# A change to a kernel

A Trainium2 kernel in Tile for eight cores. Each change is traced through the code before it is run; then its result is given, and at the end why.

## The inputs

From the reference program:

~~~python
D_MODEL = 2048
BATCH = 1
SEQ = 256
DEPTH = 2
HEAD_DIM = 128
ROT_DIM = HEAD_DIM // 4
ROPE_THETA = 500000.0
NORM_EPS = 1e-6
DIL_GROUPS = ((128, 1), (512, 4), (2048, 16))
A_SLOTS = D_MODEL // 512
A_HEADS = A_SLOTS * len(DIL_GROUPS)
A_WIDTH = A_SLOTS * HEAD_DIM
B_Q_HEADS = D_MODEL // 256
B_KV_HEADS = B_Q_HEADS // 4
B_HALF_WINDOW = 128
B_WIDTH = B_Q_HEADS * HEAD_DIM
C_HEADS = D_MODEL // 256
C_DK = 128
C_DV = 128
C_WIDTH = C_HEADS * C_DV
C_CHUNK = 64
N_BRANCHES = 3
SPLIT_SIZES = (
    3 * A_HEADS * HEAD_DIM,
    A_WIDTH,
    B_Q_HEADS * HEAD_DIM,
    B_KV_HEADS * HEAD_DIM,
    B_KV_HEADS * HEAD_DIM,
    B_WIDTH,
    C_HEADS * C_DK,
    C_HEADS * C_DK,
    C_HEADS * C_DK,
    C_HEADS * C_DV,
    C_WIDTH,
    N_BRANCHES * D_MODEL,
)
IN_COLS = sum(SPLIT_SIZES)
kernel_name = "hybrid_dilated_window_hgrn2_encoder"
_drawn_inputs = setup_float32
def setup_float32(seed: int = 0) -> dict:
    key = jax.random.key(0)
    ks = jax.random.split(key, 12)
    f32 = jnp.float32
    def dense(k, shape, fan_in):
        return jax.random.normal(k, shape, f32) * (fan_in ** -0.5)
    return {
        "x": jax.random.normal(ks[0], (BATCH, SEQ, D_MODEL), f32),
        "pre_norm": 1.0 + 0.05 * jax.random.normal(ks[1], (DEPTH, D_MODEL), f32),
        "post_norm": 1.0 + 0.05 * jax.random.normal(ks[2], (DEPTH, D_MODEL), f32),
        "w_in": dense(ks[3], (DEPTH, D_MODEL, IN_COLS), D_MODEL),
        "sink_logits": 0.5 * jax.random.normal(ks[4], (DEPTH, B_Q_HEADS), f32),
        "hgrn_lower_bounds": 0.5 * jax.random.normal(ks[5], (DEPTH, C_HEADS * C_DK), f32),
        "hgrn_norm": 1.0 + 0.05 * jax.random.normal(ks[6], (DEPTH, C_WIDTH), f32),
        "w_branch_a": dense(ks[7], (DEPTH, A_WIDTH, D_MODEL), A_WIDTH),
        "w_branch_b": dense(ks[8], (DEPTH, B_WIDTH, D_MODEL), B_WIDTH),
        "w_branch_c": dense(ks[9], (DEPTH, C_WIDTH, D_MODEL), C_WIDTH),
        "w_out": dense(ks[10], (DEPTH, D_MODEL, D_MODEL), D_MODEL),
    }
def setup_float32(seed=0):
    import zlib
    import numpy as np
    out = dict(_drawn_inputs(seed))
    spreads = {}
    factors = {'sink_logits': 8.0}
    for name, (base, spread) in spreads.items():
        noise = np.random.default_rng([zlib.crc32(name.encode()), seed]).standard_normal(out[name].shape)
        drawn = base * np.exp(spread * noise) if base else spread * noise
        out[name] = __import__('jax').numpy.asarray(drawn.astype(out[name].dtype))
    for name, factor in factors.items():
        out[name] = (out[name] * factor).astype(out[name].dtype)
    return out
def setup_inputs():
    return {k: jnp.asarray(v).astype(jnp.bfloat16) for k, v in setup_float32(0).items()}
~~~

## The kernel

This version passes the check below. Parts that the changes do not touch are left out, as marked.

~~~python
from contextlib import ExitStack
import numpy as np
import ml_dtypes
import concourse.bass as bass
from concourse import mybir
BF = mybir.dt.bfloat16
F32 = mybir.dt.float32
ACT = mybir.ActivationFunctionType
OP = mybir.AluOpType
AX = mybir.AxisListType
CORES = ("core_a", "core_b", "hbm")
GROUPS = [list(range(8))]
S = 256
D = 2048
EPS = 1e-6
SCALE = 128 ** -0.5
NEG = -1e30
FLOOR = 3e-5
C_BASE, KV_BASE = 7680, 6144
MERGE = 12800
def input_shard_spec():
    return {
        "x": (None, CORES, None),
        "w_branch_a": (None, None, CORES),
        "w_branch_b": (None, None, CORES),
        "w_branch_c": (None, None, CORES),
        "w_out": (None, CORES, None),
    }
def tables():
    t = np.arange(S)
    inv = 500000.0 ** (-np.arange(0, 32, 2, dtype=np.float32) / 32)
    ang = t[:, None].astype(np.float32) * inv[None, :]
    cos = np.concatenate([np.cos(ang), np.cos(ang)], 1).T
    sin = np.concatenate([-np.sin(ang), np.sin(ang)], 1).T
    n = np.arange(128)
    rope = np.zeros((2, 32, 2, 896), np.float32)
    mask = np.zeros((2, 128, 512), np.float32)
    for e in range(2):
        te = 2 * n + e
        for i, tab in enumerate((cos, sin)):
            rope[e, :, i, 0:640] = np.tile(tab[:, te], (1, 5))
            rope[e, :, i, 640:896] = tab
        mask[e, :, 0:256] = np.where(np.abs(te[:, None] - t[None, :]) <= 64, 0, NEG)
        mask[e, :, 256:384] = np.where((te[:, None] - te[None, :]) % 4 == 0, 0, NEG)
        mask[e, :, 384:512] = np.where((te[:, None] - te[None, :]) % 16 == 0, 0, NEG)
    maskb = np.where(np.abs(t[:, None] - t[None, :]) <= 128, 0, NEG)
    maskb = maskb.reshape(2, 128, 256).transpose(1, 0, 2)
    ident = np.eye(128)
    maskb = maskb.reshape(128, 512)
    p = np.arange(128)
    same = 2.0 * (p[:, None] // 8 == p[None, :] // 8).astype(np.float32)
    i = np.arange(128)
    sel = np.zeros((128, 4, 2, 128), np.uint16)
    s_, t_ = i[:, None], i[None, :]
    d16 = s_ // 16 == t_ // 16
    sel[:, 0] = (d16 & (t_ >= s_))[:, None]
    sel[:, 1] = (~d16 & (t_ > s_))[:, None]
    sel[:, 2] = (d16 & (t_ <= s_))[:, None]
    sel[:, 3] = (~d16 & (t_ < s_))[:, None]
    spans = np.zeros((128, 2, 6, 128), np.float32)
    spans[:, 0, 0] = s_ > t_
    spans[:, 0, 4] = s_ <= t_
    spans[:, 1, 0] = s_ >= t_
    spans[:, 1, 4] = s_ < t_
    for a, L in ((1, 64), (2, 32), (3, 16)):
        pair = s_ // (2 * L) == t_ // (2 * L)
        mid = t_ // (2 * L) * 2 * L + L
        first = t_ < mid
        spans[:, 0, a] = pair & np.where(first, (s_ > t_) & (s_ < mid), (s_ <= t_) & (s_ >= mid))
        spans[:, 1, a] = pair & np.where(first, (s_ >= t_) & (s_ < mid), (s_ < t_) & (s_ >= mid))
    mid = t_ // 16 * 16 + 7
    spans[:, 0, 5] = 1.0 * ((s_ <= t_) & (s_ > mid)) - 1.0 * ((s_ > t_) & (s_ <= mid))
    spans[:, 1, 5] = 1.0 * ((s_ >= t_) & (s_ < mid)) - 1.0 * ((s_ < t_) & (s_ >= mid))
    bf = ml_dtypes.bfloat16
    return (
        rope.astype(bf), mask.astype(bf), ident.astype(bf), maskb.astype(bf), same, sel, spans.astype(bf),
    )
def kernel(tc, ins, outs):
    nc = tc.nc
    pe, dve, act, pool, sp = nc.tensor, nc.vector, nc.scalar, nc.gpsimd, nc.sync
    out = outs[0]
    pid = sp.partition_id()
    hi = sp.snap(pid // 4)
    dhi = dve.snap(dve.partition_id() // 4)
    ahi = act.snap(act.partition_id() // 4)
    phi = pool.snap(pool.partition_id() // 4)
    plo = pe.snap((pe.partition_id() % 2) * 4)
    rope_t, mask_t, ident_t, maskb_t, same_t, sel_t, spans_t = (
        nc.inline_tensor(t, name=f"tab{i}") for i, t in enumerate(tables())
    )
    with ExitStack() as st:
        cp = st.enter_context(tc.sbuf_pool(name="const", bufs=1))
        wp = st.enter_context(tc.sbuf_pool(name="wts", bufs=1))
        hp = st.enter_context(tc.sbuf_pool(name="act", bufs=1))
        pp = st.enter_context(tc.psum_pool(name="psum", bufs=8))
        def ps(tag, shape, dt=F32):
            return pp.tile(shape, dt, tag="ps", name=tag)
        x = cp.tile([128, 2, 256], F32, name="x")
        xb = hp.tile([128, 2, 256], BF, tag="c4", name="xb")
        sp.dma_start(out=xb[:], in_=ins["x"][0].rearrange("(h j) (q f) -> (j q) h f", h=2, q=8))
        neghalf = cp.tile([128, 4], F32, name="neghalf")
        pool.memset(neghalf[:], -0.5)
        same = cp.tile([128, 128], F32, name="same")
        act.dma_start(out=same[:], in_=same_t[:])
        gains = cp.tile([128, 2, 2, 256], BF, name="gains")
        def load_gain(l, i, eng=sp):
            g = ins[("pre_norm", "post_norm")[i]][l : l + 1, :].rearrange("o (q f) -> o q f", q=8)
            eng.dma_start(out=gains[:, l, i, :], in_=g.to_broadcast([16, 8, 256]))
        ident_ = cp.tile([128, 128], BF, name="ident")
        warm = cp.tile([128, 1], F32, name="warm")
        act.activation(warm[:], neghalf[:, 0:1], ACT.Square)
        load_gain(0, 0, act)
        act.dma_start(out=ident_[:], in_=ident_t[:])
        ident = ident_[:]
        maskb = cp.tile([128, 512], BF, name="maskb")
        maska = cp.tile([128, 512], BF, name="maska")
        ropea = cp.tile([32, 2, 896], BF, name="ropea")
        sel = cp.tile([128, 4, 2, 128], mybir.dt.uint16, name="sel")
        spans = cp.tile([128, 2, 6, 128], BF, name="spans")
        lbr = cp.tile([128, 2], BF, name="lbr")
        hgr = cp.tile([128, 2], BF, name="hgr")
        skr = cp.tile([128, 2], BF, name="skr")
        def load_spans():
            sp.dma_start(out=spans[:], in_=spans_t[:])
            sp.dma_start(out=ropea[:], in_=rope_t[bass.ds(hi, 1), :, :, :].rearrange("o p i n -> p (o i) n"))
        def load_masks():
            sp.dma_start(out=sel[:], in_=sel_t[:])
            sp.dma_start(out=maskb[:], in_=maskb_t[:])
            sp.dma_start(out=maska[:], in_=mask_t[bass.ds(hi, 1), :, :].rearrange("o p n -> p (o n)"))
        def load_vectors():
            for l in range(2):
                sp.dma_start(out=lbr[:, l : l + 1], in_=ins["hgrn_lower_bounds"][l, bass.ds(pid * 128, 128)].rearrange("(p o) -> p o", o=1))
                sp.dma_start(out=hgr[:, l : l + 1], in_=ins["hgrn_norm"][l, bass.ds(pid * 128, 128)].rearrange("(p o) -> p o", o=1))
                sp.dma_start(out=skr[:, l : l + 1], in_=ins["sink_logits"][l : l + 1, bass.ds(pid, 1)].to_broadcast([128, 1]))
        z = cp.tile([128, 2, 3, 128], BF, name="z")
        pool.memset(z[:], 0.0)
        coef = cp.tile([128, 2, 2], F32, name="coef")
        sinks = cp.tile([128, 2], F32, name="sinks")
        hgain = cp.tile([128, 2], F32, name="hgain")
        def prep_consts():
            dve.memset(coef[:, 0, :], 0.5)
            d = cp.tile([128, 1], F32, name="lbd")
            dve.tensor_tensor(d[:], lbr[:, 1:2], lbr[:, 0:1], OP.subtract)
            th = cp.tile([128, 1], F32, name="lbt")
            act.activation(th[:], d[:], ACT.Tanh, scale=0.5)
            dve.tensor_scalar(coef[:, 1, 0:1], th[:], -0.25, 0.25, OP.mult, OP.add)
            dve.tensor_scalar(coef[:, 1, 1:2], th[:], 0.25, 0.75, OP.mult, OP.add)
            dve.tensor_copy(sinks[:], skr[:])
            dve.tensor_copy(hgain[:], hgr[:])
        W = [{}, {}]
# ... lines 151 to 157 left out
        for b in range(3):
            col[f"wm{b}"] = sp.snap(pid * 256 + (MERGE + b * D))
        shape = {"w0": (16, 512), "w1": (16, 512), "w2": (16, 512), "wkv": (16, 128)}
        shape.update({f"wm{b}": (16, 256) for b in range(3)})
        shape.update(wa=(4, 256), wb=(8, 256), wc=(8, 256), wo=(2, 2048))
        files = {"wa": "w_branch_a", "wb": "w_branch_b", "wc": "w_branch_c", "wo": "w_out"}
        def load(l, name, step, ks=None, gate=None, ns=None):
            k, n = shape[name]
            if name not in W[l]:
                W[l][name] = wp.tile([128, k, n], BF, tag=name, name=name)
            t = W[l][name]
            lo, hi_ = ks or (0, k)
            na, nb = ns or (0, n)
            if gate is not None:
                dve.tensor_copy(t[0:1, lo:hi_, na : na + 1].rearrange("p k o -> p (k o)"), gate[:, 0 : hi_ - lo])
            v = ins[files[name]][l].rearrange("(k p) n -> p k n", p=128) if name in files else wv[l]
            for i in range(lo, hi_, step):
                c = v[:, i : i + step, :] if name in files else v[:, i : i + step, bass.ds(col[name] + na, nb - na)]
                sp.dma_start(out=t[:, i : i + step, na:nb], in_=c)
        st4 = cp.tile([128, 2, 3, 4], F32, name="st4")
        pool.memset(st4[:], 0.0)
        pool.memset(st4[:, :, 2, 0:2], D * EPS / 8)
        def busy(n):
            t = ps("warm", [128, 256])
            for _ in range(n):
                pe.matmul(t[:], ident, z[:, 0, 0:2, :].rearrange("p a n -> p (a n)"), start=True, stop=True)
        big = hp.tile([128, 4, 8, 256], BF, tag="big", name="big")
        XT = [big[:, 2 * l : 2 * l + 2] for l in range(2)]
        XV = [t.rearrange("p h r (k j) -> p h k r j", k=16) for t in XT]
        XF = [t.rearrange("p h r (k j) -> p k r h j", k=16) for t in XT]
        XK = [t.rearrange("p h r (k j) -> p r h k j", k=16) for t in XT]
        def normed(l, h, r):
            xn = hp.tile([128, 256], BF, tag="xn", bufs=2, name="xn")
            dve.scalar_tensor_tensor(xn[:], x[:, h, :], r, gains[:, l, 0, :], OP.mult, OP.mult)
            return xn
        def send_x(l, h, xn, cc, sem):
            tr = ps("tr", [128, 2, 128], BF)
            for c in range(2):
                pe.transpose(tr[:, c, :], xn[:, c * 128 : (c + 1) * 128], ident)
            send = hp.tile([128, 256], BF, tag="send", bufs=2, name="send")
            sv = send[:].rearrange("p (q c j) -> p c j q", q=8, c=2)
            act.copy(sv, tr[:].rearrange("p c (j q) -> p c j q", q=8))
            inc = cc.remote_dma_broadcast_einops(XT[l][:, h], send[:], remote_sem=cc.sems[sem], repeat="R p f -> S p R f")
            cc.wait_inc(cc.sems[sem], inc, acquire=[XT[l][:, h]])
            return send
        def begin(l):
            w = W[l]
            s_ = [hp.tile([128, 8, 256], BF, tag="s", bufs=2, name=f"s{i}") for i in range(2)]
            pr = {}
            def half_blocks(i, h, ns, ks=range(16)):
                for n in ns:
                    if n % 2 == 0 and 0 in ks:
                        pr[i, h] = ps("proj", [128, 2, 128])
                    for k in ks:
                        pe.matmul(pr[i, h][:, n % 2, :], w[f"w{i}"][:, k, n * 128 : (n + 1) * 128], XV[l][:, h, k], start=k == 0, stop=k == 15)
                    if n % 2 and 15 in ks:
                        half_evac(i, h, n // 2)
            def half_evac(i, h, m):
                sv = s_[i][:].rearrange("p n (s h j) -> p h n s j", h=2, j=16)
                act.copy(sv[:, h, 2 * m : 2 * m + 2], pr[i, h][:].rearrange("p n (s j) -> p n s j", j=16))
                if h == 1:
                    dve.tensor_copy(s_[i][:, 2 * m + 4 : 2 * m + 6, :], s_[i][:, 2 * m : 2 * m + 2, :])
            def chunked(i, hs):
                sv = s_[i][:].rearrange("p n (s h j) -> p h n s j", h=2, j=16)
                t = {(h, n): ps("proj", [128, 128]) for h in hs for n in range(4)}
                for k0 in (0, 8):
                    for h in hs:
                        for k in range(k0, k0 + 8):
                            for n in range(4):
                                pe.matmul(t[h, n][:], w[f"w{i}"][:, k, n * 128 : (n + 1) * 128], XV[l][:, h, k], start=k == 0, stop=k == 15)
                for h in hs:
                    for n in range(4):
                        src = t[h, n][:].rearrange("p (s j) -> p s j", j=16)
                        if n % 2:
                            dve.tensor_copy(sv[:, h, n], src)
                        else:
                            act.copy(sv[:, h, n], src)
                    if h == 1:
                        dve.tensor_copy(s_[i][:, 4:8, :], s_[i][:, 0:4, :])
            def half(i, h):
                half_blocks(i, h, (0, 1, 2, 3))
            def third(m, ns, h=None, ks=range(16)):
                for n in ns:
                    if (m, "r3") not in pr:
                        pr[m, "r3"] = ps("proj", [128, 2, 256])
                    o = (2 * m + n) * 128
                    dst, src = pr[m, "r3"][:, n, :], XF[l]
                    if h is not None:
                        dst, src = dst.rearrange("p (r h j) -> p h r j", h=2, j=16)[:, h], XV[l][:, h]
                    for k in ks:
                        pe.matmul(dst, w["w2"][:, k, o : o + 128], src[:, k], start=k == 0, stop=k == 15)
                return pr[m, "r3"]
            return s_, half_blocks, half, chunked, third
        def layer(l, cc, ev, begun):
# ... lines 252 to 254 left out
            def exchange(i):
                inc = cc.remote_dma_broadcast_einops(
                    r_[i], s_[i][:].rearrange("p s n -> p (s n)"), remote_sem=cc.sems[i], rearrange="R p (S f) -> S p R f"
                )
                cc.wait_inc(cc.sems[i], inc, acquire=[r_[i]])
            pay = hp.tile([128, 640], BF, tag="pay", name="pay")
            def gather(i, lo, hi_):
                src = pay[:, lo:hi_]
                inc = cc.remote_dma_broadcast_einops(ev[i][:], src, remote_sem=cc.sems[4 + i], repeat="R p f -> S p R f")
                cc.wait_inc(cc.sems[4 + i], inc, acquire=[ev[i][:]])
            tm = hp.tile([128, 3, 2, 256], BF, tag="tm", name="tm")
            pm = {}
            def merge(b, h, cs=(0, 1), ks=range(16)):
                if 0 in cs and 0 in ks:
                    pm[b, h] = ps("proj", [128, 2, 128])
                for c in cs:
                    for k in ks:
                        pe.matmul(pm[b, h][:, c, :], w[f"wm{b}"][:, k, c * 128 : (c + 1) * 128], XV[l][:, h, k], start=k == 0, stop=k == 15)
            def merge_gate(b, h):
                act.activation(tm[:, b, :, h * 128 : (h + 1) * 128], pm[b, h][:], ACT.Tanh, scale=0.5)
            def kv_round():
                pk = ps("o", [128, 128])
                xk = XK[l][:, bass.ds(plo, 4), :, :, :].rearrange("p r h k j -> p k r h j")
                for k in range(16):
                    pe.matmul(pk[:], w["wkv"][:, k, :], xk[:, k], start=k == 0, stop=k == 15)
                skv = hp.tile([128, 128], BF, tag="skv", name="skv")
                act.copy(skv[:], pk[:])
                inc = cc.remote_dma_broadcast_einops(RKV[:], skv[:], remote_sem=cc.sems[3], repeat="R p f -> S p R f")
                cc.wait_inc(cc.sems[3], inc, acquire=[RKV[:]])
                return skv
            if l == 0:
                chunked(0, (0, 1))
            else:
                half_round(0, 1)
            exchange(0)
            if l == 0:
                load(l, "w2", 8, gate=s_[0][0:1, 7, 0:16], ns=(0, 256))
                load(l, "wkv", 8)
                load_spans()
                chunked(1, (0,))
            else:
                load(l, "wm0", 8, gate=s_[0][0:1, 7, 0:16])
# ... lines 297 to 299 left out
            c4 = hp.tile([128, 4, 256], BF, tag="c4", name="c4")
            dve.tensor_copy(c4[:], r_[0].rearrange("p (f u) n -> p f u n", u=2)[:, :, bass.ds(dhi, 1), :].rearrange("p f u n -> p f (u n)"))
            f = hp.tile([128, 2, 256], F32, tag="f", name="f")
            act.activation(f[:], c4[:, 1:3, :], ACT.Tanh, scale=0.5)
            thq = hp.tile([128, 256], BF, tag="thq", name="thq")
            act.activation(thq[:], c4[:, 0, :], ACT.Tanh, scale=0.5)
            if l == 1:
                half_blocks(1, 1, (2, 3))
            dve.tensor_scalar(f[:], f[:], coef[:, l, 0:1], coef[:, l, 1:2], OP.mult, OP.add)
            fc = hp.tile([128, 2, 256], F32, tag="fc", name="fc")
            dve.tensor_scalar_max(fc[:], f[:], FLOOR)
            lf = hp.tile([128, 2, 256], BF, tag="lf", name="lf")
# ... lines 312 to 322 left out
            kk = hp.tile([128, 2, 256], BF, tag="kk", name="kk")
            dve.tensor_scalar(kk[:], f[:], -1.0, 1.0, OP.mult, OP.add)
            qc = hp.tile([128, 256], BF, tag="qc", name="qc")
            dve.scalar_tensor_tensor(qc[:], thq[:], 1.0, c4[:, 0, :], OP.add, OP.mult)
            s_.append(hp.tile([128, 8, 256], BF, tag="s", bufs=2, name="s2"))
            pr = {}
            def evac(m):
                act.copy(s_[2][:, 2 * m : 2 * m + 2, :], pr[m][:])
                dve.tensor_copy(s_[2][:, 2 * m + 4 : 2 * m + 6, :], s_[2][:, 2 * m : 2 * m + 2, :])
            if l == 0:
                blocks(0, (0,))
                skv = kv_round()
                load(l, "wm0", 8, gate=skv[0:1, 0:16])
                load_masks()
                load(l, "wm1", 8)
            else:
                blocks(0, (0,), 1)
                blocks(0, (1,), None, range(10))
            trl = ps("tr", [128, 2, 2, 128], BF)
            for d in range(2):
                for c in range(2):
                    pe.transpose(trl[:, d, c, :], lf[:, d, c * 128 : (c + 1) * 128], ident)
            cs = hp.tile([128, 4096], BF, tag="so", name="cs")
            lfT = cs[:, 3584:4096].rearrange("p (d c n) -> p d c n", d=2, c=2)
            dve.tensor_copy(lfT, trl[:])
            pr[0] = blocks(0, (1,), None, range(10 if l else 0, 16))
            el = cs[:, 0:2560].rearrange("p (d a n) -> p d a n", d=2, a=5)
            eqk = cs[:, 2560:3584].rearrange("p (i d n) -> p i d n", i=2, d=2)
            def far_decays(d):
                for c in range(2):
                    e = ps("sc", [128, 4, 128])
                    pe.matmul(e[:].rearrange("p a n -> p (a n)"), lfT[:, d, c, :], spans[:, d, c : c + 4, :].rearrange("p a n -> p (a n)"), start=True, stop=True)
                    act.activation(el[:, d, c : c + 4, c * 128 : (c + 1) * 128], e[:], ACT.Exp)
            def near_decays():
                g = ps("o", [128, 2, 2, 128])
                for d in range(2):
                    for c in range(2):
                        pe.matmul(g[:, d, c, :], lfT[:, d, c, :], spans[:, d, 5, :], start=True, stop=True)
                for i in range(2):
                    act.activation(eqk[:, i], g[:].rearrange("p d c n -> p d (c n)"), ACT.Exp, scale=1.0 - 2.0 * i)
            def decayed(d):
                eng = (dve, pool)[d]
                eng.tensor_tensor(eqk[:, 0, d], eqk[:, 0, d], qc[:], OP.mult)
                eng.tensor_tensor(eqk[:, 1, d], eqk[:, 1, d], kk[:, d, :], OP.mult)
                src = (kk[:, d, :], qc[:]) if d == 0 else (qc[:], kk[:, d, :])
                for c, a in enumerate(src):
                    t = el[:, d, 4 * c, c * 128 : (c + 1) * 128]
                    dve.tensor_tensor(t, t, a[:, c * 128 : (c + 1) * 128], OP.mult)
                for i, L in ((1, 64), (2, 32), (3, 16)):
                    v = lambda t: t.rearrange("p (n u l) -> p u n l", u=2, l=L)
                    for u in range(2):
                        t = v(el[:, d, i, :])[:, u]
                        dve.tensor_tensor(t, t, v(src[u])[:, u], OP.mult)
            def scores(d):
                far = ps("sc", [128, 2, 128])
                near = ps("sc", [128, 2, 128])
                for t in range(2):
                    o = t * 128
                    pe.matmul(near[:, t, :], eqk[:, 1, d, o : o + 128], eqk[:, 0, d, o : o + 128], start=True, stop=True)
                    m = el[:, d, 3, o : o + 128]
                    pe.matmul(far[:, t, :], m, m, start=True, stop=True)
                for i, L in ((2, 32), (1, 64)):
                    for n in range(128 // L):
                        a, b = 2 * L * n, 2 * L * n + L
                        ks, qs = (a, b) if d == 0 else (b, a)
                        dst = far[ks % 128 : ks % 128 + L, a // 128, qs % 128 : qs % 128 + L]
                        pe.matmul(dst, el[:, d, i, ks : ks + L], el[:, d, i, qs : qs + L], start=True, stop=True)
                ends = (el[:, d, 0, 0:128], el[:, d, 4, 128:256])
                end = ps("sc", [128, 128])
                pe.matmul(end[:], ends[d], ends[1 - d], start=True, stop=True)
                return near, far, end
            def select(d, near, far, end):
                dve.copy_predicated(z[:, d, 0:2, :], sel[:, 2 * d], near[:])
                dve.copy_predicated(z[:, d, 0:2, :], sel[:, 2 * d + 1], far[:])
            def swapped(t):
                sw = hp.tile([32, 512], BF, tag="swap", bufs=2, name="swap")
                dve.stream_shuffle(sw[:, 0 : t.shape[-1]], t, [(d + 16) % 32 for d in range(32)])
                return sw
            def rotate(t, cos, sin, u, sw):
                n = t.shape[-1]
                v = lambda a: a.rearrange("p (u n) -> p u n", u=u)
                b = hp.tile([32, 512], BF, tag="rotb", bufs=2, name="rotb")
                pool.tensor_tensor(v(b[:, 0:n]), v(t), cos, OP.mult)
                dve.tensor_tensor(v(sw[:, 0:n]), v(sw[:, 0:n]), sin, OP.mult)
                dve.tensor_tensor(t, sw[:, 0:n], b[:, 0:n], OP.add)
            def half(src, reg=dhi):
                return src.rearrange("p r (n e) -> p r n e", e=2)[:, :, :, bass.ds(reg, 1)].rearrange("p r n e -> p r (n e)")
            def picked(t, n, m, reg):
                return t.rearrange("p (f u) n -> p f u n", u=2)[:, n : n + m, bass.ds(reg, 1), :].rearrange("p f u n -> p f (u n)")
            def operands(t, m):
                v = RKV[:].rearrange("p (q m) n -> p q m n", q=2)[:, bass.ds(phi, 1), m : m + 2, :].rearrange("p q m n -> p (q m) n")
                pool.tensor_copy(t.rearrange("p (m n) -> p m n", m=2), v)
            r2, r3 = r_[1], r_[2]
            rb = hp.tile([128, 512], BF, tag="rb", name="rb")
            vbT = hp.tile([128, 256], BF, tag="vbT", name="vbT")
            ra = hp.tile([128, 896], BF, tag="ra", name="ra")
            far_decays(0)
            near_decays()
            pool.tensor_copy(ra[:, 640:896], r2[:, 3, :])
            dve.tensor_copy(ra[:, 0:384].rearrange("p (r n) -> p r n", r=3), half(r2[:, 0:3, :]))
            dve.tensor_copy(ra[:, 384:640].rearrange("p (r n) -> p r n", r=2), half(r2[:, 4:6, :]))
            pool.tensor_copy(rb[:, 0:256].rearrange("p (o n) -> p o n", o=1), picked(r2, 3, 1, phi))
            operands(rb[:, 256:512], 0)
            nat = [ropea[:, i : i + 1, 640:896].to_broadcast([32, 2, 256]) for i in range(2)]
            parts = [(ra[0:32, o : o + m], ropea[:, 0:1, o : o + m], ropea[:, 1:2, o : o + m], 1) for o, m in ((0, 512), (512, 384))]
            parts.append((rb[0:32, :], nat[0], nat[1], 2))
            sw = [swapped(p[0]) for p in parts[:2]]
            decayed(0)
            blocks(1, (0,))
            evac(0)
            far_decays(1)
            for p, t in zip(parts, sw):
                rotate(*p, t)
            rotate(*parts[2], swapped(parts[2][0]))
            operands(vbT[:], 2)
            z0 = scores(0)
            act.copy(z[:, 0, 2, :], z0[2][:])
            pr[1] = blocks(1, (1,))
            decayed(1)
# ... lines 442 to 444 left out
            if l == 0:
                load(l, "wm2", 8, gate=s_[2][0:1, 7, 0:16])
                load(l, "wb", 8)
                load(l, "wc", 8)
            sb = ps("o", [128, 2, 256])
            for i in range(2):
                pe.matmul(sb[:, i, :], rb[:, i * 128 : (i + 1) * 128], rb[:, 256:512], start=True, stop=True)
            sa = ps("sc", [128, 512])
            for o, n, q, k in ((0, 256, 0, 640), (256, 128, 128, 384), (384, 128, 256, 512)):
                pe.matmul(sa[:, o : o + n], ra[:, q : q + 128], ra[:, k : k + n], start=True, stop=True)
            trv = ps("tr", [128, 2, 2, 128], BF)
            for i in range(2):
                pe.transpose(trv[:, 0, i, :], vbT[:, i * 128 : (i + 1) * 128], ident)
                pe.transpose(trv[:, 1, i, :], c4[:, 3, i * 128 : (i + 1) * 128], ident)
            vbc = hp.tile([128, 2, 2, 128], BF, tag="vbc", name="vbc")
            act.copy(vbc[:], trv[:])
            vb, vc = vbc[:, 0], vbc[:, 1]
            mx = hp.tile([128, 2], F32, tag="mx", name="mx")
            smb = hp.tile([128, 2, 256], F32, tag="f", name="smb")
            for i in range(2):
                dve.tensor_tensor_reduce(
                    smb[:, i, :], sb[:, i, :], maskb[:, i * 256 : i * 256 + 256], SCALE, sinks[:, l : l + 1], OP.add, OP.max, mx[:, i : i + 1]
                )
            nmx = hp.tile([128, 2], F32, tag="nmx", name="nmx")
            dve.tensor_scalar_mul(nmx[:], mx[:], -1.0)
            pbm = hp.tile([128, 2, 256], BF, tag="pbm", name="pbm")
            den = hp.tile([128, 2], F32, tag="den", name="den")
            for i in range(2):
                act.activation(pbm[:, i, :], smb[:, i, :], ACT.Exp, bias=nmx[:, i : i + 1], accum_out=den[:, i : i + 1])
            es = hp.tile([128, 2], F32, tag="es", name="es")
            act.activation(es[:], mx[:], ACT.Exp, bias=sinks[:, l : l + 1], scale=-1.0)
            merge(0, 0, (0,))
            z1 = scores(1)
            merge(0, 0, (1,))
            act.copy(z[:, 1, 2, :], z1[2][:])
            select(1, *z1)
            mxa = hp.tile([128, 1], F32, tag="mxa", name="mxa")
            sma = hp.tile([128, 512], F32, tag="fc", name="sma")
            dve.tensor_tensor_reduce(sma[:], sa[:], maska[:], SCALE, NEG, OP.add, OP.max, mxa[:])
            dve.tensor_scalar_mul(mxa[:], mxa[:], -1.0)
            dve.tensor_tensor(den[:], den[:], es[:], OP.add)
            dve.reciprocal(den[:], den[:])
            for i in range(2):
                dve.tensor_scalar_mul(pbm[:, i, :], pbm[:, i, :], den[:, i : i + 1])
            first8, last8 = range(8), range(8, 16)
            oc = ps("o", [128, 2, 128])
            for t, terms in enumerate((((0, 0, 0), (1, 0, 0), (1, 2, 1)), ((0, 2, 0), (0, 1, 1), (1, 1, 1)))):
                for i, (d, blk, sb_) in enumerate(terms):
                    pe.matmul(oc[:, t, :], z[:, d, blk, :], vc[:, sb_, :], start=i == 0, stop=i == 2)
            ssc = hp.tile([128, 2], F32, tag="ssc", name="ssc")
            junk = hp.tile([128, 256], BF, tag="sq", name="junk")
            for t in range(2):
                act.activation(junk[:, 0:128], oc[:, t, :], ACT.Square, accum_out=ssc[:, t : t + 1])
            msc = hp.tile([128, 2], F32, tag="msc", name="msc")
            dve.tensor_scalar(msc[:], ssc[:], 1.0 / 128, 4 * EPS, OP.mult, OP.add)
            rsc = hp.tile([128, 2], F32, tag="rsc", name="rsc")
            pool.tensor_tensor(rsc[:], msc[:], neghalf[:, 0:2], OP.pow)
            thg = hp.tile([128, 2, 256], BF, tag="thg", name="thg")
            act.activation(thg[:], picked(r3, 2, 2, ahi), ACT.Tanh, scale=0.5)
            va12 = hp.tile([128, 3, 128], BF, tag="va12", name="va12")
# ... lines 505 to 510 left out
            ptb = hp.tile([128, 2, 256], BF, tag="ptb", name="ptb")
            act.copy(ptb[:], trp[:].rearrange("p a b c -> p a (b c)"))
            pa = hp.tile([128, 512], BF, tag="pa", name="pa")
            dna = hp.tile([128, 1], F32, tag="dna", name="dna")
# ... lines 515 to 518 left out
            gbc = hp.tile([128, 2, 256], BF, tag="gbc", name="gbc")
            dve.tensor_tensor(gbc[:], thg[:], picked(r3, 2, 2, dhi), OP.mult)
            on = hp.tile([128, 2, 128], BF, tag="on", name="on")
# ... lines 522 to 537 left out
            va = hp.tile([128, 4, 128], BF, tag="va", name="va")
            act.copy(va[:], trv[:])
            tha = hp.tile([128, 128], BF, tag="tha", name="tha")
# ... lines 541 to 547 left out
            pta = hp.tile([128, 4, 128], BF, tag="pta", name="pta")
            dve.tensor_copy(pta[:], trp[:])
            ga = hp.tile([128, 128], BF, tag="ga", name="ga")
# ... lines 551 to 568 left out
            def rest(b, cs=(0, 1), ks=range(16)):
                merge(b, 1, cs, ks)
                if 1 in cs and 15 in ks:
                    merge_gate(b, 1)
            return tm, rest
        def tail(l, ev, tm, rest, cc, rs, after):
# ... lines 575 to 577 left out
            yT = hp.tile([128, 2, 2, 128], BF, tag="yT", name="yT")
            py = {}
            def products(h, c, bs=(1, 2, 0)):
                cs = slice(c * 128, (c + 1) * 128)
                if 1 in bs:
                    py[h, c] = ps("o", [128, 3, 128])
                for b in bs:
                    wt, n = (("wa", 4), ("wb", 8), ("wc", 8))[b]
                    for i in range(n):
                        src = eva[:, i, h] if b == 0 else evb[:, i, b - 1, h]
                        pe.matmul(py[h, c][:, b, :], w[wt][:, i, cs], src, start=i == 0, stop=i == n - 1)
            yp = {}
            def gated(h, c):
                yp[h, c] = hp.tile([128, 3, 128], F32, tag="yp", bufs=2, name="yp")
                dve.scalar_tensor_tensor(yp[h, c][:], tm[:, :, c, h * 128 : (h + 1) * 128], 1.0, py[h, c][:], OP.add, OP.mult)
            def added(h, c, eng=dve):
                t = yp[h, c]
                eng.tensor_tensor(t[:, 0, :], t[:, 0, :], t[:, 1, :], OP.add)
                eng.tensor_tensor(yT[:, c, h, :], t[:, 0, :], t[:, 2, :], OP.add)
            so = hp.tile([128, 2, 2, 1024], BF, tag="so", name="so")
# ... lines 598 to 669 left out
        def row_sums(l, h, rs, both):
            og = hp.tile([128, 256], F32, tag="og", bufs=2, name="og")
            sq = hp.tile([128, 256], BF, tag="sq", name="sq")
            po = [ps("tr", [128, 128]) for u in range(2)]
            for u in range(2):
                fs = slice(u * 128, (u + 1) * 128)
                for r in range(8):
                    pe.matmul(po[u][:], ident, rs[:, h, u, r, :], start=r == 0, stop=r == 7)
                act.activation(sq[:, fs], po[u][:], ACT.Square, accum_out=st4[:, h, u, 0:1])
                dve.tensor_tensor(og[:, fs], po[u][:], gains[:, l, 1, fs], OP.mult)
                if both:
                    sq3 = hp.tile([128, 128], BF, tag="sq3", bufs=2, name="sq3")
                    dve.scalar_tensor_tensor(sq3[:], x[:, h, fs], 2.0, og[:, fs], OP.mult, OP.mult, accum_out=st4[:, h, u, 2:3])
            if both:
                for u in range(2):
                    fs = slice(u * 128, (u + 1) * 128)
                    act.activation(sq[:, fs], og[:, fs], ACT.Square, accum_out=st4[:, h, u, 3:4])
            return og
        def joined(h, lo, hi_):
            n = hi_ - lo
            tot = ps("sc", [128, 3, 4])
            pe.matmul(tot[:, :, 0:n], same[:], st4[:, h, :, lo:hi_], start=True, stop=True)
            ts = hp.tile([128, 4], F32, tag="ts", bufs=4, name="ts")
            dve.tensor_reduce(ts[:, 0:n], tot[:, :, 0:n].rearrange("p u n -> p n u"), AX.X, OP.add)
            return ts
        def post_scale(h):
            ts = joined(h, 0, 1)
            r = hp.tile([128, 1], F32, tag="rs", bufs=4, name="rs")
            pool.tensor_tensor(r[:], ts[:, 0:1], neghalf[:, 0:1], OP.pow)
            return r
        def next_stats(h):
            return joined(h, 1, 4)
        def next_scale(r, ts):
            t2 = hp.tile([128, 2], F32, tag="t2", bufs=2, name="t2")
            dve.scalar_tensor_tensor(t2[:, 0:1], ts[:, 2:3], r[:], ts[:, 1:2], OP.mult, OP.add)
            dve.scalar_tensor_tensor(t2[:, 1:2], t2[:, 0:1], r[:], ts[:, 0:1], OP.mult, OP.add)
            r2 = hp.tile([128, 1], F32, tag="rs", bufs=4, name="rs")
            pool.tensor_tensor(r2[:], t2[:, 1:2], neghalf[:, 0:1], OP.pow)
            return r2[:]
        def residual(h, og, r):
            dve.scalar_tensor_tensor(x[:, h, :], og[:], r[:], x[:, h, :], OP.mult, OP.add)
        RCV = hp.tile([128, 8, 256], BF, tag="r2", name="r2")
        RKV = hp.tile([128, 8, 128], BF, tag="rkv", name="rkv")
        ev = [hp.tile([128, 8, n], BF, tag=f"ev{n}", name=f"ev{n}") for n in (128, 512)]
# ... lines 714 to 716 left out
        load(0, "w0", 4, (0, 8))
        sq = hp.tile([128, 256], BF, tag="sq", name="sq")
        dve.tensor_copy(x[:], xb[:])
        for h in range(2):
            act.activation(sq[:], xb[:, h, :], ACT.Square, accum_out=st4[:, h, 0, 1:2])
            if h == 0:
                act.mul(gains[:, 0, 0, :], gains[:, 0, 0, :], 64.0)
        xn = []
        for h in range(2):
            tot = ps("sc", [128, 3])
            pe.matmul(tot[:], same[:], st4[:, h, :, 1], start=True, stop=True)
            ts = hp.tile([128, 4], F32, tag="ts", bufs=4, name="ts")
            dve.tensor_reduce(ts[:, 0:1], tot[:], AX.X, OP.add)
            r0 = hp.tile([128, 1], F32, tag="rs", bufs=4, name="rs")
            pool.tensor_tensor(r0[:], ts[:, 0:1], neghalf[:, 0:1], OP.pow)
            xn.append(r0)
        busy(2)
        xn = [normed(0, h, xn[h][:]) for h in range(2)]
        for h in range(2):
            snd = send_x(0, h, xn[h], cc, h)
        busy(10)
        act.activation(warm[:], neghalf[:, bass.ds(ahi, 1)], ACT.Square)
        first_gather.__exit__(None, None, None)
        load(0, "w0", 4, (8, 16), snd[0:1, 0:16])
        load_vectors()
# ... lines 742 to 744 left out
        for l in range(2):
# ... lines 746 to 748 left out
            rs = hp.tile([128, 2, 2, 8, 128], BF, tag="rsd", name="rsd")
# ... lines 750 to 772 left out
            else:
                ov = out[0].rearrange("(r h j) (q f) -> h (j q) r f", h=2, j=16, q=8)
                with tc.collective(replica_groups=GROUPS, shared_outs=[rs[:], XT[0]], sems=7) as cc:
# ... lines 776 to 778 left out
                    def finish(h, us):
                        xo = hp.tile([128, 256], BF, tag="xn", bufs=2, name="xo")
                        dve.scalar_tensor_tensor(xo[:], ogs[h][:], rr[h][:], x[:, h, :], OP.mult, OP.add)
                        for pr_, sem in us:
                            inc = cc.remote_dma_broadcast_einops(XT[0][pr_, h], xo[pr_, :], remote_sem=cc.sems[sem], repeat="R p f -> S p R f")
                            cc.wait_inc(cc.sems[sem], inc, acquire=[XT[0][pr_, h]])
                    def after(i):
# ... lines 786 to 791 left out
                        else:
                            t = XT[0][0:1, 0, 7, 0:1]
                            dve.tensor_copy(t, t)
                            sp.dma_start(out=ov[0], in_=XT[0][:, 0])
                            busy(12)
                            ogs[1] = row_sums(1, 1, rs, False)
                            rr[1] = post_scale(1)
                            us = [(slice(0, 64), 5), (slice(64, 128), 6)]
                            finish(1, us)
                            for pr_, _ in us:
                                sp.dma_start(out=ov[1][pr_], in_=XT[0][pr_, 1])
                    tail(1, ev, tm, rest, cc, rs, after)
~~~

## The check

Each version is built for the chip and then run in the instruction-level simulator with its race detector on. The run must end, and the outputs must be finite and agree with the reference within bounds. A version can fail by a data race, a semaphore race, a deadlock, NaN or inf, wrong values, a read of memory that it has not written, or a refusal by the build. The simulator fills memory that was never written with NaN and refuses most reads of bytes that still belong to an earlier tile. Tile gives a tile its slot at its first write; tiles of one tag take their slots in the order in which the code first writes them, while other ready work may be reordered; a deadlock over slots is found when the kernel is built.

## Change 1, to the kernel above

~~~diff
--- before.py
+++ after.py
@@ -34,29 +34,29 @@
     sin = np.concatenate([-np.sin(ang), np.sin(ang)], 1).T
     n = np.arange(128)
     rope = np.zeros((2, 32, 2, 896), np.float32)
-    mask = np.zeros((2, 128, 512), np.float32)
+    mask = np.zeros((2, 128, 1024), np.float32)
     for e in range(2):
         te = 2 * n + e
         for i, tab in enumerate((cos, sin)):
             rope[e, :, i, 0:640] = np.tile(tab[:, te], (1, 5))
             rope[e, :, i, 640:896] = tab
-        mask[e, :, 0:256] = np.where(np.abs(te[:, None] - t[None, :]) <= 64, 0, NEG)
-        mask[e, :, 256:384] = np.where((te[:, None] - te[None, :]) % 4 == 0, 0, NEG)
-        mask[e, :, 384:512] = np.where((te[:, None] - te[None, :]) % 16 == 0, 0, NEG)
-    maskb = np.where(np.abs(t[:, None] - t[None, :]) <= 128, 0, NEG)
+        mask[e, :, 0:256] = np.where(np.abs(te[:, None] - t[None, :]) > 64, 1, 0)
+        mask[e, :, 256:384] = np.where((te[:, None] - te[None, :]) % 4 != 0, 1, 0)
+        mask[e, :, 384:512] = np.where((te[:, None] - te[None, :]) % 16 != 0, 1, 0)
+    maskb = np.where(np.abs(t[:, None] - t[None, :]) > 128, 1, 0)
     maskb = maskb.reshape(2, 128, 256).transpose(1, 0, 2)
     ident = np.eye(128)
-    maskb = maskb.reshape(128, 512)
+    mask[:, :, 512:] = maskb.reshape(128, 512)
     p = np.arange(128)
     same = 2.0 * (p[:, None] // 8 == p[None, :] // 8).astype(np.float32)
     i = np.arange(128)
-    sel = np.zeros((128, 4, 2, 128), np.uint16)
+    sel = np.zeros((128, 4, 128), np.uint16)
     s_, t_ = i[:, None], i[None, :]
     d16 = s_ // 16 == t_ // 16
-    sel[:, 0] = (d16 & (t_ >= s_))[:, None]
-    sel[:, 1] = (~d16 & (t_ > s_))[:, None]
-    sel[:, 2] = (d16 & (t_ <= s_))[:, None]
-    sel[:, 3] = (~d16 & (t_ < s_))[:, None]
+    sel[:, 0] = d16 & (t_ >= s_)
+    sel[:, 1] = ~d16 & (t_ > s_)
+    sel[:, 2] = d16 & (t_ <= s_)
+    sel[:, 3] = ~d16 & (t_ < s_)
     spans = np.zeros((128, 2, 6, 128), np.float32)
     spans[:, 0, 0] = s_ > t_
     spans[:, 0, 4] = s_ <= t_
@@ -73,7 +73,7 @@
     spans[:, 1, 5] = 1.0 * ((s_ >= t_) & (s_ < mid)) - 1.0 * ((s_ < t_) & (s_ >= mid))
     bf = ml_dtypes.bfloat16
     return (
-        rope.astype(bf), mask.astype(bf), ident.astype(bf), maskb.astype(bf), same, sel, spans.astype(bf),
+        rope.astype(bf), mask.astype(np.int8), ident.astype(bf), same, sel, spans.astype(np.int8),
     )
 def kernel(tc, ins, outs):
     nc = tc.nc
@@ -85,7 +85,7 @@
     ahi = act.snap(act.partition_id() // 4)
     phi = pool.snap(pool.partition_id() // 4)
     plo = pe.snap((pe.partition_id() % 2) * 4)
-    rope_t, mask_t, ident_t, maskb_t, same_t, sel_t, spans_t = (
+    rope_t, mask_t, ident_t, same_t, sel_t, spans_t = (
         nc.inline_tensor(t, name=f"tab{i}") for i, t in enumerate(tables())
     )
     with ExitStack() as st:
@@ -100,33 +100,39 @@
         sp.dma_start(out=xb[:], in_=ins["x"][0].rearrange("(h j) (q f) -> (j q) h f", h=2, q=8))
         neghalf = cp.tile([128, 4], F32, name="neghalf")
         pool.memset(neghalf[:], -0.5)
+        ident_ = cp.tile([128, 128], BF, name="ident")
+        pool.dma_start(out=ident_[:], in_=ident_t[:])
+        ident = ident_[:]
+        st4 = cp.tile([128, 2, 3, 4], F32, name="st4")
+        pool.memset(st4[:], 0.0)
+        pool.memset(st4[:, :, 2, 0:2], D * EPS / 8)
         same = cp.tile([128, 128], F32, name="same")
         act.dma_start(out=same[:], in_=same_t[:])
         gains = cp.tile([128, 2, 2, 256], BF, name="gains")
         def load_gain(l, i, eng=sp):
             g = ins[("pre_norm", "post_norm")[i]][l : l + 1, :].rearrange("o (q f) -> o q f", q=8)
             eng.dma_start(out=gains[:, l, i, :], in_=g.to_broadcast([16, 8, 256]))
-        ident_ = cp.tile([128, 128], BF, name="ident")
         warm = cp.tile([128, 1], F32, name="warm")
         act.activation(warm[:], neghalf[:, 0:1], ACT.Square)
         load_gain(0, 0, act)
-        act.dma_start(out=ident_[:], in_=ident_t[:])
-        ident = ident_[:]
-        maskb = cp.tile([128, 512], BF, name="maskb")
-        maska = cp.tile([128, 512], BF, name="maska")
+        masks = cp.tile([128, 1024], BF, name="masks")
+        maska, maskb = masks[:, 0:512], masks[:, 512:1024]
         ropea = cp.tile([32, 2, 896], BF, name="ropea")
-        sel = cp.tile([128, 4, 2, 128], mybir.dt.uint16, name="sel")
+        sel = cp.tile([128, 4, 128], mybir.dt.uint16, name="sel")
         spans = cp.tile([128, 2, 6, 128], BF, name="spans")
         lbr = cp.tile([128, 2], BF, name="lbr")
         hgr = cp.tile([128, 2], BF, name="hgr")
         skr = cp.tile([128, 2], BF, name="skr")
         def load_spans():
-            sp.dma_start(out=spans[:], in_=spans_t[:])
+            s8 = hp.tile([128, 1536], mybir.dt.int8, tag="yp", bufs=2, name="s8")
+            sp.dma_start(out=s8[:], in_=spans_t[:].rearrange("p d a n -> p (d a n)"))
+            pool.tensor_copy(spans[:].rearrange("p d a n -> p (d a n)"), s8[:])
+            m8 = hp.tile([128, 1024], mybir.dt.int8, tag="rsd", name="m8")
+            sp.dma_start(out=m8[:], in_=mask_t[bass.ds(hi, 1), :, :].rearrange("o p n -> p (o n)"))
+            pool.tensor_scalar_mul(masks[:], m8[:], NEG)
             sp.dma_start(out=ropea[:], in_=rope_t[bass.ds(hi, 1), :, :, :].rearrange("o p i n -> p (o i) n"))
-        def load_masks():
+        def load_selects():
             sp.dma_start(out=sel[:], in_=sel_t[:])
-            sp.dma_start(out=maskb[:], in_=maskb_t[:])
-            sp.dma_start(out=maska[:], in_=mask_t[bass.ds(hi, 1), :, :].rearrange("o p n -> p (o n)"))
         def load_vectors():
             for l in range(2):
                 sp.dma_start(out=lbr[:, l : l + 1], in_=ins["hgrn_lower_bounds"][l, bass.ds(pid * 128, 128)].rearrange("(p o) -> p o", o=1))
@@ -174,13 +180,10 @@
             for i in range(lo, hi_, step):
                 c = v[:, i : i + step, :] if name in files else v[:, i : i + step, bass.ds(col[name] + na, nb - na)]
                 sp.dma_start(out=t[:, i : i + step, na:nb], in_=c)
-        st4 = cp.tile([128, 2, 3, 4], F32, name="st4")
-        pool.memset(st4[:], 0.0)
-        pool.memset(st4[:, :, 2, 0:2], D * EPS / 8)
         def busy(n):
-            t = ps("warm", [128, 256])
+            t = ps("warm", [128, 128])
             for _ in range(n):
-                pe.matmul(t[:], ident, z[:, 0, 0:2, :].rearrange("p a n -> p (a n)"), start=True, stop=True)
+                pe.matmul(t[:], ident, ident, start=True, stop=True)
         big = hp.tile([128, 4, 8, 256], BF, tag="big", name="big")
         XT = [big[:, 2 * l : 2 * l + 2] for l in range(2)]
         XV = [t.rearrange("p h r (k j) -> p h k r j", k=16) for t in XT]
@@ -289,8 +292,8 @@
             exchange(0)
             if l == 0:
                 load(l, "w2", 8, gate=s_[0][0:1, 7, 0:16], ns=(0, 256))
+                load_spans()
                 load(l, "wkv", 8)
-                load_spans()
                 chunked(1, (0,))
             else:
                 load(l, "wm0", 8, gate=s_[0][0:1, 7, 0:16])
@@ -333,7 +336,7 @@
                 blocks(0, (0,))
                 skv = kv_round()
                 load(l, "wm0", 8, gate=skv[0:1, 0:16])
-                load_masks()
+                load_selects()
                 load(l, "wm1", 8)
             else:
                 blocks(0, (0,), 1)
@@ -392,17 +395,21 @@
                 pe.matmul(end[:], ends[d], ends[1 - d], start=True, stop=True)
                 return near, far, end
             def select(d, near, far, end):
-                dve.copy_predicated(z[:, d, 0:2, :], sel[:, 2 * d], near[:])
-                dve.copy_predicated(z[:, d, 0:2, :], sel[:, 2 * d + 1], far[:])
+                dve.copy_predicated(z[:, d, 0:2, :], sel[:, 2 * d : 2 * d + 1, :].to_broadcast([128, 2, 128]), near[:])
+                dve.copy_predicated(z[:, d, 0:2, :], sel[:, 2 * d + 1 : 2 * d + 2, :].to_broadcast([128, 2, 128]), far[:])
             def swapped(t):
                 sw = hp.tile([32, 512], BF, tag="swap", bufs=2, name="swap")
                 dve.stream_shuffle(sw[:, 0 : t.shape[-1]], t, [(d + 16) % 32 for d in range(32)])
                 return sw
-            def rotate(t, cos, sin, u, sw):
+            def cosines(t, cos, sin, u):
                 n = t.shape[-1]
                 v = lambda a: a.rearrange("p (u n) -> p u n", u=u)
                 b = hp.tile([32, 512], BF, tag="rotb", bufs=2, name="rotb")
                 pool.tensor_tensor(v(b[:, 0:n]), v(t), cos, OP.mult)
+                return b
+            def rotate(t, cos, sin, u, sw, b):
+                n = t.shape[-1]
+                v = lambda a: a.rearrange("p (u n) -> p u n", u=u)
                 dve.tensor_tensor(v(sw[:, 0:n]), v(sw[:, 0:n]), sin, OP.mult)
                 dve.tensor_tensor(t, sw[:, 0:n], b[:, 0:n], OP.add)
             def half(src, reg=dhi):
@@ -421,19 +428,21 @@
             pool.tensor_copy(ra[:, 640:896], r2[:, 3, :])
             dve.tensor_copy(ra[:, 0:384].rearrange("p (r n) -> p r n", r=3), half(r2[:, 0:3, :]))
             dve.tensor_copy(ra[:, 384:640].rearrange("p (r n) -> p r n", r=2), half(r2[:, 4:6, :]))
-            pool.tensor_copy(rb[:, 0:256].rearrange("p (o n) -> p o n", o=1), picked(r2, 3, 1, phi))
-            operands(rb[:, 256:512], 0)
             nat = [ropea[:, i : i + 1, 640:896].to_broadcast([32, 2, 256]) for i in range(2)]
             parts = [(ra[0:32, o : o + m], ropea[:, 0:1, o : o + m], ropea[:, 1:2, o : o + m], 1) for o, m in ((0, 512), (512, 384))]
             parts.append((rb[0:32, :], nat[0], nat[1], 2))
+            cb = [cosines(*p) for p in parts[:2]]
+            pool.tensor_copy(rb[:, 0:256].rearrange("p (o n) -> p o n", o=1), picked(r2, 3, 1, phi))
+            operands(rb[:, 256:512], 0)
             sw = [swapped(p[0]) for p in parts[:2]]
+            for p, t, b in zip(parts, sw, cb):
+                rotate(*p, t, b)
+            cb = cosines(*parts[2])
             decayed(0)
             blocks(1, (0,))
             evac(0)
             far_decays(1)
-            for p, t in zip(parts, sw):
-                rotate(*p, t)
-            rotate(*parts[2], swapped(parts[2][0]))
+            rotate(*parts[2], swapped(parts[2][0]), cb)
             operands(vbT[:], 2)
             z0 = scores(0)
             act.copy(z[:, 0, 2, :], z0[2][:])
@@ -467,20 +476,20 @@
                 )
             nmx = hp.tile([128, 2], F32, tag="nmx", name="nmx")
             dve.tensor_scalar_mul(nmx[:], mx[:], -1.0)
+            merge(0, 0, (0,))
+            z1 = scores(1)
+            merge(0, 0, (1,))
+            act.copy(z[:, 1, 2, :], z1[2][:])
             pbm = hp.tile([128, 2, 256], BF, tag="pbm", name="pbm")
             den = hp.tile([128, 2], F32, tag="den", name="den")
             for i in range(2):
                 act.activation(pbm[:, i, :], smb[:, i, :], ACT.Exp, bias=nmx[:, i : i + 1], accum_out=den[:, i : i + 1])
             es = hp.tile([128, 2], F32, tag="es", name="es")
             act.activation(es[:], mx[:], ACT.Exp, bias=sinks[:, l : l + 1], scale=-1.0)
-            merge(0, 0, (0,))
-            z1 = scores(1)
-            merge(0, 0, (1,))
-            act.copy(z[:, 1, 2, :], z1[2][:])
             select(1, *z1)
             mxa = hp.tile([128, 1], F32, tag="mxa", name="mxa")
             sma = hp.tile([128, 512], F32, tag="fc", name="sma")
-            dve.tensor_tensor_reduce(sma[:], sa[:], maska[:], SCALE, NEG, OP.add, OP.max, mxa[:])
+            dve.tensor_tensor_reduce(sma[:], sa[:], maska, SCALE, NEG, OP.add, OP.max, mxa[:])
             dve.tensor_scalar_mul(mxa[:], mxa[:], -1.0)
             dve.tensor_tensor(den[:], den[:], es[:], OP.add)
             dve.reciprocal(den[:], den[:])
@@ -717,10 +726,9 @@
         load(0, "w0", 4, (0, 8))
         sq = hp.tile([128, 256], BF, tag="sq", name="sq")
         dve.tensor_copy(x[:], xb[:])
+        dve.tensor_scalar_mul(gains[:, 0, 0, :], gains[:, 0, 0, :], 64.0)
         for h in range(2):
             act.activation(sq[:], xb[:, h, :], ACT.Square, accum_out=st4[:, h, 0, 1:2])
-            if h == 0:
-                act.mul(gains[:, 0, 0, :], gains[:, 0, 0, :], 64.0)
         xn = []
         for h in range(2):
             tot = ps("sc", [128, 3])
@@ -730,11 +738,11 @@
             r0 = hp.tile([128, 1], F32, tag="rs", bufs=4, name="rs")
             pool.tensor_tensor(r0[:], ts[:, 0:1], neghalf[:, 0:1], OP.pow)
             xn.append(r0)
-        busy(2)
+        busy(4)
         xn = [normed(0, h, xn[h][:]) for h in range(2)]
         for h in range(2):
             snd = send_x(0, h, xn[h], cc, h)
-        busy(10)
+        busy(20)
         act.activation(warm[:], neghalf[:, bass.ds(ahi, 1)], ACT.Square)
         first_gather.__exit__(None, None, None)
         load(0, "w0", 4, (8, 16), snd[0:1, 0:16])
@@ -793,7 +801,7 @@
                             t = XT[0][0:1, 0, 7, 0:1]
                             dve.tensor_copy(t, t)
                             sp.dma_start(out=ov[0], in_=XT[0][:, 0])
-                            busy(12)
+                            busy(24)
                             ogs[1] = row_sums(1, 1, rs, False)
                             rr[1] = post_scale(1)
                             us = [(slice(0, 64), 5), (slice(64, 128), 6)]
~~~

### Trace

1. Hunks in order.
- Tables: `mask` grows to [2,128,1024] of 0/1 flags and absorbs `maskb`. `sel` drops its repeated axis to (128,4,128). `mask` and `spans` become int8. The `maskb` table leaves the tuple.
- Unpacking loses `maskb_t`.
- `ident_` is loaded by `pool.dma_start`. The `st4` memsets move up.
- `masks` [128,1024] BF replaces two tiles, and `maska`/`maskb` become slices of it.
- `load_spans` stages through `s8` (tag "yp", bufs=2) and `m8` (tag "rsd"), with Pool conversions. `load_masks` becomes `load_selects`.
- `busy` multiplies `ident` by `ident` into [128,128].
- `load_spans()` precedes `load(l, "wkv", 8)`.
- `select` broadcasts `sel`.
- `rotate` splits off `cosines` (tag "rotb"), and the Pool and VectorE order changes.
- `merge(0,0)`, `scores(1)` and the copy of `z1[2]` move before the Exps.
- The gain multiply by 64 moves to VectorE. The `busy` counts double.

2. Table values. Old `maskb` held NEG where the distance exceeds 128; the new one holds 1 there. Old `mask` held NEG where `% 4 == 0` fails; the new one holds 1 at `% 4 != 0`. The same inversion is made for 16 and for 64. `mask[:, :, 512:] = maskb.reshape(128, 512)` broadcasts over e=0,1. Then `tensor_scalar_mul(masks[:], m8[:], NEG)` gives 1 → -1e30 rounded to bf16, which the old table also was, and 0 → -0.0, harmless under OP.add. `spans` holds only -1, 0 and 1: in slot 5 the two terms of each expression never overlap. Int8 keeps these exactly.

3. Unpacking count: the return has rope, mask, ident, same, sel, spans, which is six, against six names in the same order.

4. Does `m8` fit its borrowed slot? 1024 bytes lie inside the rsd tile of 2·2·8·128·2 = 8192 bytes. `s8` is 1536 bytes against yp's 3·128·4 = 1536. Neither tag grows. `sel` shrinks from 2048 to 1024 bytes per partition, and `masks` equals the two old tiles.

5. Could the borrowed tags deadlock? `m8` is first written inside layer 0, through `load_spans`, which runs only under `if l == 0`. `rs` is created in the `for l` body after three omitted lines (746 to 748) and is filled by peers in the tail's exchange. If `rs` claimed the slot before `load_spans` ran, `m8` would wait for a tile whose release needs `masks`. `rs` receives its data from `tail`, whose arguments `tm, rest` come from `layer`, so its data cannot arrive before layer 0's code. The printed collective naming `rs[:]` in `shared_outs` is opened after that tile call. Layer 0's corresponding lines are left out, and nothing printed claims the slot earlier. `m8`'s last reader is the Pool multiply, which waits only on an SP DMA, so the release comes early. Peers' writes into `rs` come in a collective that names `rs`, whose slot on each core follows the release of `m8`.

6. Tag "yp": `s8` takes one of two slots and is released by the Pool copy. The tiles in `gated` come later in code order, since they need `tm`. No cycle appears.

7. Does Pool stall on something that waits for Pool? The `s8` and `m8` DMAs sit on SP behind w2, whose gate is a VectorE copy of `s_[0]`, written by `chunked(0)`. That chain contains no later Pool work. First use of `spans` is `far_decays(0)` on PE, after the Pool write in code, so the dependency is tracked. First use of `masks` is the later reductions. `ropea` is still loaded before `cosines`.

8. Pool legality: int8 SBUF in, bf16 SBUF out, no PSUM. The `ident` DMA has equal dtypes on both sides. The Trainium skill's DMA page allows plain copies from GpSimd, and no cast happens in these DMAs: `s8` and `m8` are int8 on both sides, as SP requires.

9. `maska` and `maskb` are now access patterns. `maskb[:, i * 256 : i * 256 + 256]` slices a 512-column view, and `maska` is passed without `[:]`. Both remain valid [128,n] operands. Columns 0:512 are A and 512:1024 are B, matching the table.

10. `select`: `sel[:, 2d:2d+1, :]` is [128,1,128], broadcast to [128,2,128], matching `z[:, d, 0:2, :]` and `near`. The old table repeated the same plane along that axis (`[:, None]`), so values agree. Indices 0,1 for d=0 and 2,3 for d=1 match. All operands start at partition 0, so the quadrant hazard for two SBUF inputs does not arise.

11. "rotb", bufs=2, by hand. `cosines` for parts 0 and 1 takes slots 0 and 1. `rotate` of both reads them and releases both. `cosines(parts[2])` then takes the third tile, after those rotates in code. Would the third be requested before a release? No: the list covers `parts[:2]` only. "swap" likewise: two, two rotates, then the third. `cosines` reads `t` before `rotate` overwrites it; part 2 reads `rb`, written by the Pool copy and `operands` just above. Parts 0 and 1 read `ra[0:32, 0:896]`, fully written by the three copies above. VectorE waits on Pool's cosines, which wait on earlier VectorE copies of `ra` and on `ropea`. Pool's next wait is `r2`/RKV, not VectorE. No circle.

12. Moved `scores(1)`. PSUM allocations of tag "ps", 8 slots: the sequence sb, sa, trv, pm[0,0], near, far, end is unchanged, because the Exps allocate none. Could ACT's copy of `z1[2]` now block an Exp that frees a slot? The Exps read only `smb`, `mx` and `nmx`, all SBUF, so no slot depends on them. `sb` is freed by VectorE reductions issued earlier, and `trv` by the ACT copy issued earlier. `decayed(1)` precedes in code. `select(1)` still follows.

13. `busy`: lhsT and rhs are both [128,128] bf16 in SBUF, output 512 bytes in one bank. `ident` is written by the Pool DMA before use; `z` is still memset for `select`. The result is never read.

14. Gains: `tensor_scalar_mul` of `gains[:, 0, 0, :]` by 64 is a power of two, exact in bf16. It follows the ACT-queue load and precedes `normed`. The other gain slices are disjoint. The `st4` memsets precede every accumulator write, and the overlapping second memset stays after the first in code on Pool, with the overlap tracked.

15. Weighing. Values, shapes, space, operand rules and slot rotation all close on printed lines. The riskiest new access is `m8` in the "rsd" slot, closed by `rs` being created after the omitted layer lines and filled only from `tail`; the remaining doubt lies in lines 742 to 772. The forecast is that the version passes.

Verdict before the run: it passes the check (chance of passing: 87 in 100).

### Result

The version passed the check.

## Why change 1 passed

A near version deadlocked:

~~~text
concourse.bass_interp.DeadlockException: Deadlock detected!
Tile s8_399 (needed by I-400, InstDMACopy from kernel.py::128) is waiting for a slot of tag 'ev512' of pool 'act' (bufs=1); all of that tag's slots are held by ev512_148.
If the tiles on a line above must be live at the same time, raise bufs= for their tag or give some of them another tag.
Core 0, ins I-401, InstTensorCopy from kernel.py::129 deadlocked waiting for instruction I-400, InstDMACopy from kernel.py::128 to complete in instruction I-401
Core 0, ins I-403, InstDMACopy from kernel.py::131 deadlocked waiting for instruction I-400, InstDMACopy from kernel.py::128 to start in instruction I-403
[cut]
~~~

From that version to this one:

~~~diff
--- before.py
+++ after.py
@@ -125,5 +125,5 @@
         skr = cp.tile([128, 2], BF, name="skr")
         def load_spans():
-            s8 = hp.tile([128, 1536], mybir.dt.int8, tag="ev512", name="s8")
+            s8 = hp.tile([128, 1536], mybir.dt.int8, tag="yp", bufs=2, name="s8")
             sp.dma_start(out=s8[:], in_=spans_t[:].rearrange("p d a n -> p (d a n)"))
             pool.tensor_copy(spans[:].rearrange("p d a n -> p (d a n)"), s8[:])
~~~

The change stages the int8 tables in slots borrowed from other tags. The place most open to failure is `s8` inside `load_spans`, which layer 0 calls after its first exchange, behind the load of `w2`. Here it is `hp.tile([128, 1536], mybir.dt.int8, tag="yp", bufs=2, name="s8")`. The printed uses of "yp" are this one and `gated`, which reads `tm` and so is written later in the code. On the printed lines both slots are therefore free at the call. The tile's last reader is the Pool copy into `spans`, which waits only for the SP load, so the slot comes back early.

The near version differs in that line alone: `tag="ev512"`. Its message says `s8_399` waits for a slot of 'ev512' (bufs=1), held by `ev512_148`. That is the tile made in `ev = [hp.tile([128, 8, n], BF, tag=f"ev{n}", name=f"ev{n}") for n in (128, 512)]` before the layers. It receives gathers in `layer` and is handed to `tail`, so it stays live past `load_spans`. The printed lines do not show where it took the slot; that it held it is what the message says. The Pool copy I-401 then waits for the load I-400, and the load I-403 waits for I-400 to start. The rule, stated by the message, is that a tile needs a slot that no live tile of its tag holds.

On a chip. No chip run of this version is shown, and a pass in the simulator leaves that open.

The trace in hindsight. The forecast was right. Step 6 decided it: "yp" has two slots and its other printed tile, in `gated`, comes later in the code. Steps 4 and 5 support it for `m8`: 1024 bytes in an 8192-byte tile, with `rs` created after left-out lines 746 to 748; the call of `layer` is not printed. Step 5 rested partly on left-out lines (746 to 748 and the layer 0 collective) and said so; the result settles that doubt for the simulator. Step 6 looked only at the printed uses of "yp". Recounted: 1536 bytes for `s8` against 3·128·4 = 1536; six tables for six names; two "rotb" tiles before the third. One statement is false: step 12 says that the Exps read only `smb`, `mx` and `nmx`, but the Exp into `es` also reads `sinks` as its bias. `sinks` is an SBUF tile too, so the step's conclusion stands.

To carry over. When a change stages data in a slot borrowed from another tag, check that no tile of that tag first written earlier is still live there, comparing its `bufs` with the later readers of the tiles already holding slots.
